# A change to a kernel

A Trainium2 kernel in raw Bass for eight cores. Each change is traced through the code before it is run; then its result is given, and at the end why.

## The inputs

From the reference program:

~~~python
D_MODEL = 1024
BATCH = 1
SEQ = 1024
DEPTH = 1
DEC_BATCH = 8
DEC_SEQ = 1
PAST_LEN = 2048
PAGE_SIZE = 128
SSM_EXPAND = 2
D_INNER = SSM_EXPAND * D_MODEL
SSM_HEAD_DIM = 64
SSM_HEADS = D_INNER // SSM_HEAD_DIM
SSM_GROUPS = 4
SSM_HPG = SSM_HEADS // SSM_GROUPS
D_STATE = 128
CONV_W = 4
CONV_DIM = D_INNER + 2 * SSM_GROUPS * D_STATE
SSD_CHUNK = 128
SB_HEAD_DIM = 64
SB_HEADS = D_MODEL // SB_HEAD_DIM
SB_KV_HEADS = 4
SB_REP = SB_HEADS // SB_KV_HEADS
SB_Q_BLOCK = 128
SB_SCALE = SB_HEAD_DIM ** -0.5
SB_BIAS_INIT = -7.0
D_FF = 4 * D_MODEL
DEEPNORM_ALPHA = (2.0 * DEPTH) ** 0.25
DEEPNORM_BETA = (8.0 * DEPTH) ** -0.25
LN_EPS = 1e-5
RMS_EPS = 1e-5
IN_SIZES = (D_INNER, CONV_DIM, SSM_HEADS, SB_HEADS * SB_HEAD_DIM,
            SB_KV_HEADS * SB_HEAD_DIM, SB_KV_HEADS * SB_HEAD_DIM, 2 * D_MODEL)
IN_DIM = sum(IN_SIZES)
IN_SPLITS = tuple(int(s) for s in np.cumsum(IN_SIZES)[:-1])
kernel_name = "hybrid_ssd_stickbreak_deepnorm_step"
~~~

The reference program's inputs, by name, type and shape, before any split over the cores:

~~~text
x_prompt: float32 [1, 1024, 1024]
x_sample: float32 [8, 1, 1024]
cache_k: float32 [1, 160, 128, 4, 64]
cache_v: float32 [1, 160, 128, 4, 64]
state_ssm: float32 [1, 8, 32, 64, 128]
state_conv: float32 [1, 8, 3, 3072]
page_table: int32 [8, 16]
w_in: float32 [1, 1024, 8736]
conv_w: float32 [1, 4, 3072]
conv_b: float32 [1, 3072]
dt_bias: float32 [1, 32]
a_log: float32 [1, 32]
d_skip: float32 [1, 32]
ssm_norm_w: float32 [1, 2048]
w_ssm_br: float32 [1, 2048, 1024]
w_attn_br: float32 [1, 1024, 1024]
sb_logit_bias: float32 [1, 16]
w_out: float32 [1, 1024, 1024]
ln1_g: float32 [1, 1024]
ln1_b: float32 [1, 1024]
w_up: float32 [1, 1024, 4096]
w_down: float32 [1, 4096, 1024]
ln2_g: float32 [1, 1024]
ln2_b: float32 [1, 1024]
~~~

## The kernel

This version passes the check below. Parts that the changes do not touch are left out, as marked.

~~~python
from contextlib import ExitStack
import numpy as np
import concourse.bass as bass
from concourse import mybir
F32 = mybir.dt.float32
F32R = mybir.dt.float32r
I32 = mybir.dt.int32
ACT = mybir.ActivationFunctionType
ALU = mybir.AluOpType
AX_X = mybir.AxisListType.X
NCORES = 8
D = 1024
SEQ = 1024
NDEC = 8
KT = D // 128
OWN = SEQ // NCORES
OWN0 = SEQ - OWN
NT = SEQ + 2
W = OWN + 1
NCH = SEQ // 128
HALF = NCH // 2
D_INNER = 2048
XT = D_INNER // 128
HEADS = 32
GROUPS = 4
CONV_DIM = D_INNER + 2 * GROUPS * 128
CT = CONV_DIM // 128
SB_HEADS = 16
HD = 64
PAST = 2048
COL_DT = D_INNER + CONV_DIM
PAGES = 16
N_POOL = 160
D_FF = 4096
UPT = D_FF // 128
SCALE = HD ** -0.5
ALPHA = 2.0 ** 0.25
EPS = 1e-5
FAR = 1e30
NPIECE = NT // 3
PIECES = [(n * NPIECE, (n + 1) * NPIECE) for n in range(3)]
RAWLEN = 3 + SEQ + 4
ACCLEN = RAWLEN - 3
CW = 4 + W
RAWC = 3 + OWN + 4
ACCC = RAWC - 3
NTAIL = 7
U_DT = 0
U_B = U_DT + 1
U_Q = U_B + GROUPS
U_K = U_Q + KT
U_V = U_K + 2
U_C = U_V + 2
U_SLOT = U_C + GROUPS
U_GATE = U_SLOT + 2 * XT
U_ATT = U_GATE + 2 * KT
U_SSM = U_ATT + KT
U_OUT = U_SSM + 2 * KT
U_UP = U_OUT + KT
U_DOWN = U_UP + UPT
N_UNIT = U_DOWN + 4 * KT
SPLIT = ([U_B + n for n in range(GROUPS)] + [U_K, U_K + 1, U_V, U_V + 1]
         + [U_SLOT + 2 * t + 1 for t in range(XT)])
PACED = [U_B + 2, U_B + 3, U_K + 1, U_V, U_V + 1]
KEY_PACE = [(U_B + 2, 0), (U_B + 2, 1), (U_B + 2, 2), (U_B + 3, 0), (U_B + 3, 1), (U_B + 3, 2), (U_Q, 2)]
VALUE_PACE = [(U_K + 1, 0), (U_K + 1, 1), (U_K + 1, 2), (U_V, 0), (U_V, 1), (U_V, 2), (U_V + 1, 0)]
LOADS = ([n for n in range(U_Q)] + [U_K] + [n for n in range(U_Q, U_K)] + [n for n in range(U_K + 1, N_UNIT)])
RING = 5
SETS = 2
BLOCK = 256
BLOCKS = SEQ // BLOCK
WARM, BRIDGE = 28, 4
FIRST_W = 2
MORE = (2 * KT * NT - (UPT + 2 * KT) * W) // (KT * 128)
O_GATE, O_ATT, O_SSM, O_OUT, O_UP = 0, 2 * KT, 3 * KT, 4 * KT, 5 * KT
O_DOWN = O_UP + UPT
OBANKS = 5
FIRST = 4
FOLD = 3
ADDED = 12
CENTRE = ((0, 2), (2, 4), (4, 5))
BY_VECTOR = (2, 5)
BY_SCALAR = tuple(n for n in range(KT) if n not in BY_VECTOR)
C_ID, C_TRI, C_KEEP, C_FAR, C_ONE, C_LIVE, C_ROW = 0, 128, 256, 384, 512, 640, 650
C_SEL, C_SELJ, C_LATER, C_FOLD, C_END = 651, 779, 795, 923, 939
def build(nc):
    def din(name, shape, dt=F32):
        return nc.dram_tensor(name, shape, dt, kind="ExternalInput").ap()
    def dout(name, shape):
        return nc.dram_tensor(name, shape, F32, kind="ExternalOutput").ap()
    x_in = din("x", [128, KT, NT])
    xo_in = din("xown_in", [128, KT, CW])
    w_in = din("w", [N_UNIT - 1, 128, KT * 128])
    wdt_in = din("wdt", [128, KT, HEADS])
    cst_in = din("cst", [128, C_END])
    convp_in = din("convp", [128, CT, 8])
    headp_in = din("headp", [128, 2])
    colp_in = din("colp", [128, 3 * 16 + 4 * KT])
    sbd_in = din("sbd", [128, 1])
    pages_in = din("pages", [128, PAGES], I32)
    cache_k = din("cache_k", [N_POOL * 128, 256])
    cache_v = din("cache_v", [N_POOL * 128, 256])
    h0_in = din("h0", [128, XT, 128])
    y_out = dout("y", [128, KT, W])
    kv_out = dout("kv", [128, 4, W])
    hl_out = dout("hl", [XT, 128, 128])
    tail_out = dout("tail", [128, CT, NTAIL])
    hd_out = dout("hd", [128, XT, 128])
    cum_scr = nc.dram_tensor("cum_scr", [HEADS, OWN], F32, kind="Internal").ap()
    with ExitStack() as ctx:
        def sb(name, shape, dt=F32):
            return ctx.enter_context(nc.sbuf_tensor(name, shape, dt))
        def sem(name):
            return ctx.enter_context(nc.semaphore(name))
        def next_at():
            return -(-nc.sbuf_base // 32) * 32
        x_at = next_at()
        xh = sb("xh", [128, KT, NT], F32R)
        xl = sb("xl", [128, KT, NT], F32R)
        late = nc.alloc_sbuf_tensor_at("late", [128, 2 * KT * NT], F32, offset=x_at)
        xo = sb("xo", [128, KT, CW])
        ring = sb("ring", [128, RING, KT, 128])
        wh = sb("wh", [128, SETS, KT, 128], F32R)
        wl = sb("wl", [128, SETS, KT, 128], F32R)
        cst = sb("cst_sb", [128, C_END])
        convp = sb("convp_sb", [128, CT, 8])
        headp = sb("headp_sb", [128, 2])
        colp = sb("colp_sb", [128, 3 * 16 + 4 * KT])
        sbd = sb("sbd_sb", [128, 1])
        ptab = sb("ptab", [128, PAGES], I32)
        pidx = sb("pidx", [128, PAGES], I32)
        kT_at = next_at()
        kT_v = sb("kT_v", [128, 2 * NT])
        vtok_at = next_at()
        vtok = sb("vtok", [128, NCH, 256])
        spare = nc.alloc_sbuf_tensor_at("spare", [128, 2, KT, 128], F32R, offset=vtok_at)
        bown = sb("bown", [128, GROUPS, W])
        cown = sb("cown", [128, GROUPS, ACCC])
        btok = sb("btok", [128, NCH, GROUPS * 128])
        qT = sb("qT", [128, KT, W])
        aT = qT
        hT_v = sb("hT_v", [128, XT * W])
        big_at = next_at()
        big = sb("big", [128, 4608])
        qsplit = nc.alloc_sbuf_tensor_at("qsplit", [128, 2, OWN], F32R, offset=kT_at)
        ksplit = nc.alloc_sbuf_tensor_at("ksplit", [128, 2, SEQ], F32R, offset=big_at + 4 * 2560)
        raw = sb("raw", [128, RAWLEN + 1])
        xs = sb("xs", [128, ACCLEN])
        xown = sb("xown", [128, 2, W])
        work = sb("work", [128, 4 * 1024 + 256])
        hst = sb("hst", [128, 2, 128])
# ... lines 152 to 161 left out
        PS = ctx.enter_context(nc.psum_tensor("PS", [128, 8, 512], F32))
        def cut(base, off, *shape):
            n = int(np.prod(shape))
            v = base[:, off:off + n]
            if len(shape) == 2:
                v = v.rearrange("p (a b) -> p a b", a=shape[0])
            elif len(shape) == 3:
                v = v.rearrange("p (a b c) -> p a b c", a=shape[0], b=shape[1])
            return v
# ... lines 171 to 175 left out
        lnp = colp[:, 48:48 + 4 * KT].rearrange("p (a n) -> p a n", a=4)
        kT = cut(kT_v, 0, 2, NT)
        hT = cut(hT_v, 0, XT, W)
        vT = cut(hT_v, 0, 2, NT)
        xin_a, xin_b = cut(work, 0, 4, NT), cut(big, 0, 4, NT)
        xin = [xin_a[:, k, :] for k in range(4)] + [xin_b[:, k, :] for k in range(4)]
        kst = cut(vtok[:, :, :].rearrange("p c n -> p (c n)"), 0, 4, 512)
        page = cut(big, 0, PAGES, 256)
        cbm = cut(big, 0, GROUPS, 128)
        M = cut(big, 512, 2, 2, 128)
        CE = cut(big, 1024, 2, 2, 128)
# ... lines 187 to 190 left out
        after = small[:, 49:50]
# ... lines 192 to 211 left out
        more = [cut(late, (UPT + 2 * KT) * W + KT * 128 * n, KT, 128) for n in range(MORE)]
        s_x = [sem(f"s_x{k}") for k in range(KT)]
        s_w = [sem(f"s_w{n}") for n in range(RING + MORE)]
        s_first, s_scaled, s_folded = sem("s_first"), sem("s_scaled"), sem("s_folded")
        s_cst, s_convp, s_par = sem("s_cst"), sem("s_convp"), sem("s_par")
        s_own, s_xo = sem("s_own"), sem("s_xo")
        s_xh, s_xl, s_wh, s_wl = sem("s_xh"), sem("s_xl"), sem("s_wh"), sem("s_wl")
        s_ptab, s_pidx = sem("s_ptab"), sem("s_pidx")
        s_kpg, s_vpg, s_pace = sem("s_kpg"), sem("s_vpg"), sem("s_pace")
# ... lines 221 to 248 left out
        s_rms, s_rmsq, s_gs = sem("s_rms"), sem("s_rmsq"), sem("s_gs")
        s_hid, s_yr = sem("s_hid"), sem("s_yr")
        s_mean, s_ctr, s_sqs, s_var, s_std, s_rstd, s_nd, s_ln_even, s_ln_odd, s_acc = (
            sem("s_mean"), sem("s_ctr"), sem("s_sqs"), sem("s_var"), sem("s_std"), sem("s_rstd"), sem("s_nd"),
            sem("s_ln_even"), sem("s_ln_odd"), sem("s_acc"))
        block = ctx.enter_context(nc.Block())
        place, loads, before = {}, {}, {}
        for i, u in enumerate(LOADS):
            n = (u - U_GATE) % len(s_w)
            further = u >= U_GATE and n >= RING
            at = n if further else (U_GATE + n if u >= U_GATE else i) % RING
            earlier = [v for v in LOADS[:i] if place[v] == at]
            place[u] = at
            loads[u] = len(earlier) + 1
            before[u] = earlier[-1] if earlier else U_GATE - 1 if further else None
        def tile_at(u):
            return ring[:, place[u]] if place[u] < RING else more[place[u] - RING]
        def split_at(u):
            i = SPLIT.index(u)
            return (spare[:, 0], spare[:, 1]) if u == U_B + 2 else (wh[:, i % SETS], wl[:, i % SETS])
        def split_done(u):
            return SPLIT.index(u) + 2
        def set_user(u):
            i = SPLIT.index(u)
            if u == U_B + 2 or i < SETS:
                return None
            return U_B if u == U_K else SPLIT[i - SETS]
        def loaded(u):
            return s_w[place[u]], 16 * loads[u]
        def evacuated(o):
            if o < O_ATT:
                return s_gev, o + 1
            if o < O_UP:
                return s_bev, o - O_ATT + 1
            if o < O_DOWN:
                return s_uev, o - O_UP + 1
            return s_dev, o - O_DOWN + 1
        def normed(l, n):
            if n in BY_VECTOR:
                return s_ln_odd, len(BY_VECTOR) * l + BY_VECTOR.index(n) + 1
            return s_ln_even, len(BY_SCALAR) * l + BY_SCALAR.index(n) + 1
        @block.sync
        def _(sp):
            def load(u):
                old = before[u]
                if old in SPLIT and place[u] < RING:
                    sp.wait_ge(s_wl, split_done(old))
                elif old is not None:
                    sp.wait_ge(s_unit, old + 1)
                sp.dma_start(tile_at(u).rearrange("p k n -> p (k n)"), w_in[u - 1]).then_inc(s_w[place[u]], 16)
            def load_cum(t):
                if t >= 2:
                    sp.wait_ge(s_y, t - 1)
                else:
                    sp.wait_ge(s_odc, 4)
                    sp.wait_ge(s_cumw, 16)
                sp.dma_start(CE[:, t % 2].rearrange("p h l -> p (h l)"),
                              cum_scr[2 * t:2 * t + 2].rearrange("h l -> (h l)").rearrange("(o n) -> o n", o=1)
                              .to_broadcast([128, 2 * OWN])).then_inc(s_cumr[t % 2], 16)
            for k in range(KT):
                sp.dma_start(xin[k], x_in[:, k, :]).then_inc(s_x[k], 16)
            sp.dma_start(headp[:, :], headp_in).then_inc(s_par, 16)
            sp.dma_start(colp[:, :], colp_in).then_inc(s_par, 16)
            sp.dma_start(sbd[:, :], sbd_in).then_inc(s_par, 16)
            sp.dma_start(convp[:, :, :], convp_in).then_inc(s_convp, 16)
            load(U_B + 2)
            sp.dma_start(cst[:, :], cst_in).then_inc(s_cst, 16)
            load(U_B + 3)
            sp.dma_start(xo[:, :, :], xo_in).then_inc(s_xo, 16)
            for u in LOADS[RING:]:
                load(u)
                t, odd = divmod(u - U_SLOT - RING - 1, 2)
                if not odd and 0 <= t < XT:
                    load_cum(t)
                if u == U_SLOT + 2:
                    sp.wait_ge(s_kv, 4)
                    sp.dma_start(kv_out[:, 0:2, :], kT[:, :, OWN0:OWN0 + W]).then_inc(s_out, 16)
                    sp.dma_start(kv_out[:, 2:4, :], vT[:, :, OWN0:OWN0 + W]).then_inc(s_out, 16)
            sp.wait_ge(s_tail, CT)
            sp.dma_start(tail_out, tail[:, :, :]).then_inc(s_out, 16)
            for lo in range(0, KT, 2):
                hi = lo + 2
                sp.wait_ge(*normed(1, hi - 2))
                sp.wait_ge(*normed(1, hi - 1))
                sp.dma_start(y_out[:, lo:hi, :], res[:, lo:hi, :]).then_inc(s_out, 16)
            sp.wait_ge(s_out, 16 * 7)
            for n in range(4):
                sp.wait_ge(s_hdo[n], 16 * (XT // 4))
            sp.wait_ge(s_hlo, 16 * XT)
        @block.tensor
        def _(pe):
            mm, tr = nc.tensor.matmul, nc.tensor.transpose
            def passes(out, u, k, hi, lo, start, stop):
                w_hi, w_lo = (w[:, k, :] for w in split_at(u))
                mm(out, w_hi, hi, start=start, stop=False)
                mm(out, w_hi, lo, start=False, stop=False)
                return mm(out, w_lo, hi, start=False, stop=stop)
            def all_tokens(u, b0, between=()):
                paced = u in PACED
                pe.wait_ge(s_wl, split_done(u))
                order = [(k, n) for n in range(3) for k in range(KT)]
                for i, (k, n) in enumerate(order):
                    lo, hi = PIECES[n]
                    op = passes(PS[:, b0 + n, 0:NPIECE], u, k, xh[:, k, lo:hi], xl[:, k, lo:hi], k == 0,
                                k == KT - 1)
                    if i == len(order) - 1:
                        op.then_inc(s_unit, 1)
                    elif paced and k == KT - 1:
                        op.then_inc(s_pace, 1)
                    for f in between:
                        f(i)
            def weights(u):
                pe.wait_ge(*loaded(u))
                return tile_at(u)
            def own_tokens(u, out, before=0):
                w = weights(u)
                for k in range(KT):
                    op = mm(out, w[:, k, :], xo[:, k, 4 - before:CW], start=(k == 0), stop=(k == KT - 1))
                op.then_inc(s_unit, 1)
            def turn_tokens(src, b0):
                for c in range(NCH):
                    op = tr(PS[:, b0 + c // 4, 128 * (c % 4):128 * (c % 4) + 128], src[:, 128 * c:128 * c + 128], ident)
                return op
            def step_of_unit(u, b0, k):
                for n, (lo, hi) in enumerate(PIECES):
                    op = passes(PS[:, b0 + n, 0:NPIECE], u, k, xh[:, k, lo:hi], xl[:, k, lo:hi], k == 0,
                                k == KT - 1)
                if k == KT - 1:
                    op.then_inc(s_unit, 1)
            def step_of_dt(k):
                for b in range(BLOCKS):
                    rows = 32 * (BLOCKS - 1 - b)
                    op = mm(PS[rows:rows + HEADS, 6, 0:BLOCK + 2], wdt[:, k, :], xin[k][:, BLOCK * b:BLOCK * b + BLOCK + 2],
                            start=(k == 0), stop=(k == KT - 1))
                if k == KT - 1:
                    op.then_inc(s_unit, 1)
            pe.wait_ge(s_init, 1)
            def zeros(count):
                for _ in range(count):
                    mm(PS[:, 7, 0:128], sqacc[:, 0:128], sqacc[:, 0:128], start=True, stop=True)
            zeros(WARM)
            pe.wait_ge(s_w[0], 16)
            for k in range(KT + 3):
                if k < KT:
                    pe.wait_ge(s_x[k], 16)
                    step_of_dt(k)
                    if k == 0:
                        zeros(BRIDGE)
                for n in range(2):
                    lag = 1 + 2 * n
                    if n == 0 and k == lag:
                        pe.wait_ge(s_wl, 1)
                    if k == lag + (FIRST_W if n == 0 else 0):
                        pe.wait_ge(s_wl, split_done(U_B + n))
                    if 0 <= k - lag < KT:
                        pe.wait_ge(s_xl, k - lag + 1)
                        step_of_unit(U_B + n, 3 - 3 * n, k - lag)
            def turn_b(j):
                if j == 0:
                    pe.wait_ge(s_cst, 16)
                pe.wait_ge(s_silu, j + 1)
                if j:
                    pe.wait_ge(s_btok, j)
                turn_tokens(xs, 6).then_inc(s_btr, 1)
            def between_b2(i):
                if i == 11:
                    pe.wait_ge(s_dt, 1)
                    turn_b(0)
            def between_b3(i):
                if i == 6:
                    turn_b(1)
# ... lines 420 to 437 left out
            def turn_dt():
                pe.wait_ge(s_dt, 16)
                pe.wait_ge(s_btok, 4)
                for j in range(2):
                    tr(PS[:, 6, 128 * j:128 * j + 128], dte[:, 128 * j:128 * j + 128], ident)
                tr(PS[:, 6, 256:288], dtr[0:HEADS, 128:256], ident[0:HEADS, 0:HEADS])
                tr(PS[:, 6, 288:320], dtu[0:HEADS, 128:256], ident[0:HEADS, 0:HEADS])
                for n in range(2):
                    op = mm(PS[:, 6, 320 + 16 * n:336 + 16 * n], sel, dtl[0:HEADS, 16 * n:16 * n + 16], start=True, stop=True)
                op.then_inc(s_dtT, 1)
            def key_scores(c):
                pe.wait_ge(s_kst, 4 * c + 4)
                for jb in range(4):
                    op = mm(PS[96 - 32 * jb:128 - 32 * jb, 3, :], qbd[:, c, :], kst[:, jb, :], start=(c == 0), stop=(c == 1))
                op.then_inc(s_zmm, 1)
# ... lines 453 to 470 left out
            def between_keys(i):
                if i == 1:
                    turn_dt()
                elif i % 2 == 1 and 3 <= i < 21:
                    key_step(i // 2 - 1)
# ... lines 476 to 506 left out
            Y, PV, SIN, SOWN = (PS[:, 7, 128 * n:128 * n + 128] for n in range(4))
# ... lines 508 to 519 left out
            def turn_weights(t):
                pe.wait_ge(s_we, t + 1)
                turn_tokens(zb, 5).then_inc(s_wtr, 1)
# ... lines 523 to 551 left out
            def turn_x(t):
                pe.wait_ge(s_silu, GROUPS + t + 1)
                pe.wait_ge(s_wtc, t + 1)
                turn_tokens(xs, 5).then_inc(s_xtr, 1)
            def state(t):
                g = t // (XT // GROUPS)
                pe.wait_ge(s_xw, 2 * t + 2)
                pe.wait_ge(s_pvc, t + 1)
                if t:
                    pe.wait_ge(s_y1, t)
                for c in range(NCH):
                    op = mm(SIN if c < NCH - 1 else SOWN, btok[:, c, 128 * g:128 * g + 128], xw[:, 128 * c:128 * c + 128],
                            start=(c in (0, NCH - 1)), stop=(c >= NCH - 2))
                op.then_inc(s_st, 1)
            def slot_zero_b0():
                turn_tokens(vT[:, 1, :], 3).then_inc(s_vtr, 1)
# ... lines 568 to 578 left out
            for t in range(XT):
# ... lines 580 to 609 left out
                if t:
                    state(t - 1)
            def out_units(o, us, src, ready=None):
                if o >= OBANKS:
                    pe.wait_ge(*evacuated(o - OBANKS))
                for n, u in enumerate(us):
                    w = weights(u)
                    for k in range(KT):
                        i = KT * n + k
                        if ready is not None:
                            pe.wait_ge(*ready(i))
                        op = mm(PS[:, o % OBANKS, 0:W], w[:, k, :], src[:, i, :], start=(i == 0),
                                stop=(i == KT * len(us) - 1))
                    op.then_inc(s_unit, 1)
# ... lines 624 to 673 left out
                sums(0, O_OUT, n)
            def unit_of_scaled(n):
                pe.wait_ge(*evacuated(O_UP + n - OBANKS))
                w = weights(U_UP + n)
                for k in range(KT):
                    if n == 0:
                        pe.wait_ge(s_scaled, k + 2)
                    op = mm(PS[:, (O_UP + n) % OBANKS, 0:W + 2], w[:, k, :], scaled[:, k, :], start=(k == 0), stop=(k == KT - 1))
                op.then_inc(s_unit, 1)
            for n in range(FOLD):
                unit_of_scaled(n)
            for n in range(FOLD, UPT):
                out_units(O_UP + n, [U_UP + n], res, (lambda i: normed(0, i)) if n == FOLD else None)
            for n in range(KT):
                out_units(O_DOWN + n, [U_DOWN + 4 * n + p for p in range(4)], hid,
                          (lambda i: (s_hid, i + 1)) if n == 0 else None)
                sums(1, O_DOWN, n)
        @block.scalar
        def _(act):
            def fn(out, in_, f, **kw):
                return nc.scalar.activation(out, in_, f, **kw)
            def split_w(u):
                i = SPLIT.index(u)
                act.wait_ge(*loaded(u))
                if set_user(u) is not None:
                    act.wait_ge(s_unit, set_user(u) + 1)
                nc.scalar.copy(split_at(u)[0], tile_at(u)).then_inc(s_wh, 1)
            def split_x(k):
                act.wait_ge(s_x[k], 16)
                nc.scalar.copy(xh[:, k, :], xin[k]).then_inc(s_xh, 1)
            def keep_raw(i, ct, b0):
                if i:
                    act.wait_ge(s_conv, 4 * i)
                    act.wait_ge(s_tail, i if i <= GROUPS else i + GROUPS)
                nc.scalar.copy(raw[:, 3:3 + 2 * NPIECE].rearrange("p (a b) -> p a b", a=2), PS[:, b0:b0 + 2, 0:NPIECE])
                nc.scalar.copy(raw[:, 3 + 2 * NPIECE:3 + SEQ], PS[:, b0 + 2, 0:SEQ - 2 * NPIECE])
                nc.scalar.copy(raw[:, 3 + SEQ:6 + SEQ], convp[:, ct, 5:8])
                nc.scalar.copy(raw[:, RAWLEN - 1:RAWLEN], PS[:, b0 + 2, SEQ - 2 * NPIECE:SEQ + 1 - 2 * NPIECE]).then_inc(s_raw, 1)
            def first_tap(i, ct):
                act.wait_ge(s_raw, i + 1)
                if 0 < i <= GROUPS:
                    act.wait_ge(s_btr, i)
                elif i:
                    act.wait_ge(s_xtr, i - GROUPS)
                else:
                    act.wait_ge(s_init, 3)
                fn(xs[:, :], raw[:, 0:ACCLEN], ACT.Identity, bias=convp[:, ct, 4:5], scale=convp[:, ct, 0:1]).then_inc(s_conv, 1)
            def conv_silu(i, own):
                act.wait_ge(s_conv, 4 * i + 4)
                fn(own[:, 0:OWN], xs[:, OWN0:SEQ], ACT.Silu)
                fn(own[:, OWN:OWN + 1], xs[:, ACCLEN - 1:ACCLEN], ACT.Silu).then_inc(s_own, 1)
                act.wait_ge(s_own, i + 1)
                fn(xs[:, :], xs[:, :], ACT.Silu).then_inc(s_silu, 1)
            def keep_all(n, dst, b0):
                act.wait_ge(s_unit, U_K + n + 1)
                nc.scalar.copy(dst.rearrange("p (a b) -> p a b", a=3), PS[:, b0:b0 + 3, 0:NPIECE]).then_inc(s_kv, 1)
            def load(u):
                act.dma_start(tile_at(u).rearrange("p k n -> p (k n)"), w_in[u - 1]).then_inc(s_w[place[u]], 16)
            first = tile_at(U_B).rearrange("p k n -> p (k n)")
            cut_at = FIRST_W * 128
            act.dma_start(wdt, wdt_in).then_inc(s_w[0], 16)
            act.dma_start(first[:, 0:cut_at], w_in[U_B - 1, :, 0:cut_at]).then_inc(s_first, 16)
            act.dma_start(first[:, cut_at:], w_in[U_B - 1, :, cut_at:]).then_inc(s_w[place[U_B]], 16)
            load(U_B + 1)
            def split_first():
                act.wait_ge(s_first, 16)
                nc.scalar.copy(split_at(U_B)[0][:, 0:FIRST_W], tile_at(U_B)[:, 0:FIRST_W]).then_inc(s_wh, 1)
            def split_rest():
                act.wait_ge(*loaded(U_B))
                nc.scalar.copy(split_at(U_B)[0][:, FIRST_W:], tile_at(U_B)[:, FIRST_W:]).then_inc(s_wh, 1)
            split_first()
            for k in range(KT):
                split_x(k)
                if k == 1:
                    split_rest()
                if k == 2:
                    split_w(U_B + 1)
            act.wait_ge(s_par, 48)
            fn(headp[:, 1:2], headp[:, 1:2], ACT.Exp).then_inc(s_dta, 1)
            split_w(U_B + 2)
            act.wait_ge(s_convp, 16)
            act.wait_ge(s_unit, U_B + 1)
            keep_raw(0, 16, 3)
            first_tap(0, 16)
            act.wait_ge(s_dt, 1)
            fn(dte, dtr, ACT.Abs).then_inc(s_dta, 1)
            act.wait_ge(s_dta, 2)
            fn(dte, dte, ACT.Exp, scale=-1.0).then_inc(s_dta, 1)
            split_w(U_B + 3)
            conv_silu(0, bown[:, 0, :])
            keep_raw(1, 17, 0)
            first_tap(1, 17)
            act.preload_act_table_set("natural_log_exp_and_others")
            act.wait_ge(s_dt, 2)
            fn(dtl, dtu, ACT.Ln).then_inc(s_dta, 1)
            act.wait_ge(s_dta, 4)
            act.wait_ge(s_dt, 3)
            fn(dtu, dtl, ACT.Exp, scale=-1.0).then_inc(s_dta, 1)
            conv_silu(1, bown[:, 1, :])
            act.wait_ge(s_unit, U_B + 3)
            keep_raw(2, 18, 3)
            first_tap(2, 18)
            split_w(U_K)
            conv_silu(2, bown[:, 2, :])
            act.wait_ge(s_unit, U_B + 4)
            keep_raw(3, 19, 0)
            first_tap(3, 19)
            def decay_to_own():
                act.wait_ge(s_dt, 13)
                fn(dte[:, 0:BLOCK], dtv[:, 1:BLOCK + 1], ACT.Exp, bias=after).then_inc(s_dta, 1)
                act.wait_ge(s_dta, 6)
                fn(dte[0:HEADS, 128:256], dtu[0:HEADS, 128:256], ACT.Exp, bias=dtu[0:HEADS, 255:256], scale=-1.0).then_inc(s_dta, 1)
                fn(dtl[0:HEADS, BLOCK:BLOCK + 1], dtl[0:HEADS, BLOCK:BLOCK + 1], ACT.Exp).then_inc(s_dta, 1)
            def keep_q(n):
                act.wait_ge(s_unit, U_Q + n + 1)
                nc.scalar.copy(qT[:, n, :], PS[:, 3 + n % 3, 0:W]).then_inc(s_qev, 1)
            for n in range(4):
                if n == 3:
                    decay_to_own()
                keep_q(n)
            conv_silu(3, bown[:, 3, :])
            for n in range(4, KT):
                keep_q(n)
                if n == KT - 2:
                    split_w(U_K + 1)
            act.wait_ge(s_dtT, 2)
            act.wait_ge(s_cumw, 16)
            act.wait_ge(s_zmm, 2)
            fn(zd, PS[:, 3, :], ACT.Identity, bias=sbd[:, :], scale=SCALE).then_inc(s_zev, 1)
            fn(ld, PS[:, 3, :], ACT.Abs, bias=sbd[:, :], scale=SCALE).then_inc(s_zev, 1)
            act.preload_act_table_set("natural_log_exp_and_others")
# ... lines 805 to 827 left out
            def attention_exp(t):
                act.wait_ge(s_sub, t + 1)
                fn(zb, zb, ACT.Exp).then_inc(s_we, 1)
# ... lines 831 to 850 left out
            def keep_weights(t):
                act.wait_ge(s_wtr, t + 1)
                if t:
                    act.wait_ge(s_pv, t)
                nc.scalar.copy(wts, PS[:, 5:7, :].rearrange("p a b -> p (a b)")).then_inc(s_wtc, 1)
            def split_keys(c):
                if c == 0:
                    act.wait_ge(s_od, 1)
                    act.wait_ge(s_kv, 1)
                else:
                    act.wait_ge(s_sc, XT // 2)
                nc.scalar.copy(ksplit[:, 0, :], kT[:, c, 0:SEQ]).then_inc(s_kh, 1)
            def split_queries(n):
                if n == 0:
                    act.wait_ge(s_kl, 1)
                    act.wait_ge(s_out, 32)
                    act.wait_ge(s_qev, 1)
                else:
                    act.wait_ge(s_sc, 2 * n)
                nc.scalar.copy(qsplit[:, 0, :], qT[:, n, 0:OWN]).then_inc(s_qh, 1)
            def store_state(t):
                act.wait_ge(s_pd, 4 * t + 4)
                act.dma_start(hd_out[:, t, :], h0[:, t % 4, :]).then_inc(s_hdo[t % 4], 16)
            def load_state(t):
                if t >= 4:
                    act.wait_ge(s_hdo[t % 4], 16 * (t // 4))
                act.dma_start(h0[:, t % 4, :], h0_in[:, t, :]).then_inc(s_h0in[t % 4], 16)
            def decay_exp(t):
                act.wait_ge(s_seg, 2 * t + 2)
                fn(M[:, t % 2], M[:, t % 2], ACT.Exp)
                fn(CE[:, t % 2], CE[:, t % 2], ACT.Exp).then_inc(s_ceexp, 1)
            def slot_silu(t):
                if t >= 2:
                    act.wait_ge(s_y1, t - 1)
                    act.wait_ge(s_yd, t - 1)
                conv_silu(GROUPS + t, xown[:, t % 2, :])
# ... lines 887 to 911 left out
                    slot_silu(t - 1)
                act.wait_ge(s_zg, t + 1)
                fn(hT[:, t, :], hT[:, t, :], ACT.Silu).then_inc(s_zs, 1)
                act.preload_act_table_set("natural_log_exp_and_others")
                attention_softplus(t)
                if t % 2 and t + 1 < XT:
                    split_queries((t + 1) // 2)
                if t == XT // 2 - 1:
                    split_keys(1)
            last = XT - 1
            store_state(last - 1)
            act.wait_ge(s_unit, U_GATE)
            keep_raw(GROUPS + last, last, 0)
            first_tap(GROUPS + last, last)
            attention_exp(last)
            decay_exp(last)
            def gate(n):
                act.wait_ge(s_unit, U_GATE + n + 1)
                fn(gT[:, n, :], PS[:, (O_GATE + n) % OBANKS, 0:W], ACT.Sigmoid).then_inc(s_gev, 1)
            gate(0)
            gate(1)
            gate(2)
            keep_weights(last)
            slot_silu(last)
            for n in range(3, 2 * KT):
                gate(n)
            store_state(last)
            act.wait_ge(s_rms, 1)
            fn(nrm[:, 0, :], PS[:, 6, 0:W], ACT.Sqrt, bias=small[:, 0:1], scale=1.0 / D_INNER).then_inc(s_rmsq, 1)
            def norm_tail(l, o):
                for c, (lo, hi) in enumerate(CENTRE):
                    act.wait_ge(s_ctr, 7 * l + c + 1)
                    fn(sqs[:, lo:hi, :], res[:, lo:hi, :], ACT.Square).then_inc(s_sqs, 1)
                if l == 0:
                    nc.scalar.copy(scaled[:, :, W:W + 2], lnp[:, 0:2, :].rearrange("p a n -> p n a")).then_inc(s_scaled, 1)
                for n, before in ((KT - 3, (0, 1, 2, 3)), (KT - 2, (4, 5, 6)), (KT - 1, (7,))):
                    act.wait_ge(*evacuated(o + n))
                    fn(sqs[:, n, :], res[:, n, :], ACT.Square).then_inc(s_sqs, 1)
                    if l == 0:
                        for m in before:
                            fn(scaled[:, m, 0:W], res[:, m, :], ACT.Copy, scale=lnp[:, 0, m:m + 1]).then_inc(s_scaled, 1)
                act.wait_ge(s_rstd, 5 * l + 4)
                fn(nrm[:, 2, :], nrm[:, 2, :], ACT.Sqrt, bias=small[:, 0:1]).then_inc(s_std, 1)
                for n in BY_SCALAR:
                    act.wait_ge(s_nd, KT * l + n + 1)
                    g, b = lnp[:, 2 * l, n:n + 1], lnp[:, 2 * l + 1, n:n + 1]
                    fn(res[:, n, :], res[:, n, :], ACT.Identity, bias=b, scale=g).then_inc(s_ln_even, 1)
            norm_tail(0, O_OUT)
            for n in range(FOLD):
                act.wait_ge(s_folded, 3 * n + 3)
                fn(hid[:, n, :], hid[:, n, :], ACT.Relu, bias=fold_cols[:, 2 * n + 1:2 * n + 2], scale=-1.0).then_inc(s_uev, 1)
            for n in range(FOLD, UPT):
                act.wait_ge(s_unit, U_UP + n + 1)
                fn(hid[:, n, :], PS[:, (O_UP + n) % OBANKS, 0:W], ACT.Relu).then_inc(s_uev, 1)
            norm_tail(1, O_DOWN)
        @block.vector
        def _(dve):
            v = nc.vector
            tt, ts, stt, copy = v.tensor_tensor, v.tensor_scalar, v.scalar_tensor_tensor, v.tensor_copy
            def split_w(u):
                dve.wait_ge(s_wh, split_done(u))
                hi, lo = split_at(u)
                tt(lo, tile_at(u), hi.bitcast(F32), ALU.subtract).then_inc(s_wl, 1)
            def split_x(k):
                dve.wait_ge(s_xh, k + 1)
                tt(xl[:, k, :], xin[k], xh[:, k, :].bitcast(F32), ALU.subtract).then_inc(s_xl, 1)
            v.memset(sqacc[:, :], 0.0).then_inc(s_init, 1)
            v.memset(small[:, 0:1], EPS).then_inc(s_init, 1)
            v.memset(raw[:, 0:3], 0.0).then_inc(s_init, 1)
            v.memset(qbd[:, :, :], 0.0).then_inc(s_init, 1)
            def conv(i, ct):
                dve.wait_ge(s_raw, i + 1)
                if i < GROUPS:
                    copy(tail[:, ct, :], raw[:, SEQ:SEQ + NTAIL]).then_inc(s_tail, 1)
                for k in range(1, 4):
                    dve.wait_ge(s_conv, 4 * i + k)
                    stt(xs[:, :], raw[:, k:k + ACCLEN], convp[:, ct, k:k + 1], xs[:, :], ALU.mult, ALU.add).then_inc(s_conv, 1)
            def keep_b(j):
                dve.wait_ge(s_btr, j + 1)
                copy(btok[:, :, 128 * j:128 * j + 128],
                     PS[:, 6:8, :].rearrange("p a (c n) -> p (a c) n", n=128)).then_inc(s_btok, 1)
            def split_part(count, lo, hi):
                dve.wait_ge(s_wh, count)
                w_hi, w_lo = split_at(U_B)
                tt(w_lo[:, lo:hi], tile_at(U_B)[:, lo:hi], w_hi[:, lo:hi].bitcast(F32), ALU.subtract).then_inc(s_wl, 1)
            split_part(1, 0, FIRST_W)
            for k in range(KT):
                split_x(k)
                if k == 1:
                    split_part(2, FIRST_W, KT)
                if k == 2:
                    split_w(U_B + 1)
            dve.wait_ge(s_init, 4)
            dve.wait_ge(s_par, 48)
            dve.wait_ge(s_dta, 1)
            dve.wait_ge(s_unit, U_DT + 1)
            ts(dtr, PS[:, 6, 0:BLOCK + 2], headp[:, 0:1], None, ALU.add).then_inc(s_dt, 1)
            split_w(U_B + 2)
            dve.wait_ge(s_convp, 16)
            conv(0, 16)
            e, u, l, w = dte, dtu, dtl, dtv
            split_w(U_B + 3)
            dve.wait_ge(s_dta, 3)
            ts(u, e, 1.0, None, ALU.add).then_inc(s_dt, 1)
            dve.wait_ge(s_dt, 2)
            ts(w, u, 1.0, None, ALU.subtract).then_inc(s_dt, 1)
            dve.wait_ge(s_dt, 3)
            tt(w, e, w, ALU.subtract).then_inc(s_dt, 1)
            keep_b(0)
            conv(1, 17)
            dve.wait_ge(s_dta, 5)
            tt(w, w, u, ALU.mult).then_inc(s_dt, 1)
            dve.wait_ge(s_dt, 5)
            tt(l, l, w, ALU.add).then_inc(s_dt, 1)
            dve.wait_ge(s_dt, 6)
            stt(dtr, dtr, 0.0, l, ALU.max, ALU.add).then_inc(s_dt, 1)
            dve.wait_ge(s_dt, 7)
            ts(l, dtr, headp[:, 1:2], -1.0, ALU.mult, ALU.mult).then_inc(s_dt, 1)
            dve.wait_ge(s_dt, 8)
            dve.wait_ge(s_cst, 16)
            one = cst[:, C_ONE:C_ONE + 1]
            v.tensor_tensor_scan(dtu[0:HEADS, 128:256], one[0:HEADS, :].to_broadcast([HEADS, OWN]), dtl[0:HEADS, 128:256], 0.0,
                                 ALU.mult, ALU.add).then_inc(s_dt, 1)
            dve.wait_ge(s_dt, 9)
            v.memset(dtl[0:HEADS, 128:256], 0.0).then_inc(s_dt, 1)
            v.memset(dtv[:, BLOCK:BLOCK + 1], 0.0).then_inc(s_dt, 1)
            dve.wait_ge(s_dt, 11)
            v.tensor_tensor_scan(dtv[:, BLOCK - 1::-1], one.to_broadcast([128, BLOCK]), dtl[:, BLOCK - 1::-1], 0.0,
                                 ALU.mult, ALU.add).then_inc(s_dt, 1)
            keep_b(1)
            conv(2, 18)
            split_w(U_K)
            keep_b(2)
            conv(3, 19)
            dve.wait_ge(s_dtT, 1)
            copy(after, PS[:, 6, 0:1]).then_inc(s_dt, 1)
            dve.wait_ge(s_dta, 8)
            tt(dte[:, 0:BLOCK], dte[:, 0:BLOCK], dtr[:, 0:BLOCK], ALU.mult).then_inc(s_dt, 1)
            ts(dtl[0:HEADS, 0:16], selj, dtr[0:HEADS, BLOCK:BLOCK + 1], None, ALU.mult).then_inc(s_dt, 1)
            ts(dtl[0:HEADS, 16:32], selj, dtl[0:HEADS, BLOCK:BLOCK + 1], None, ALU.mult).then_inc(s_dt, 1)
            keep_b(3)
            split_w(U_K + 1)
            dve.wait_ge(s_dtT, 2)
            for j in range(2):
                tt(tokw[:, j:NCH:2, :], PS[:, 6, 128 * j:128 * j + 128].rearrange("p (c h) -> p c h", h=HEADS)[:, ::-1, :],
                   live[:, j:NCH:2].rearrange("p (c o) -> p c o", o=1).to_broadcast([128, BLOCKS, HEADS]), ALU.mult)
            tt(tokw[:, NCH:NCH + 2, :], PS[:, 6, 256:320].rearrange("p (c h) -> p c h", h=HEADS),
               live[:, NCH:NCH + 2].rearrange("p (c o) -> p c o", o=1).to_broadcast([128, 2, HEADS]), ALU.mult).then_inc(s_tokw, 1)
            copy(dec[:, :, :].rearrange("p a b -> p (a b)"), PS[:, 6, 320:352]).then_inc(s_dec, 1)
            dve.wait_ge(s_qev, KT)
# ... lines 1062 to 1099 left out
            def split_keys(c):
                dve.wait_ge(s_kh, c + 1)
                tt(ksplit[:, 1, :], kT[:, c, 0:SEQ], ksplit[:, 0, :].bitcast(F32), ALU.subtract).then_inc(s_kl, 1)
            def split_queries(n):
                dve.wait_ge(s_qh, n + 1)
                tt(qsplit[:, 1, :], qT[:, n, 0:OWN], qsplit[:, 0, :].bitcast(F32), ALU.subtract).then_inc(s_ql, 1)
# ... lines 1106 to 1117 left out
            def out_y(t):
                dve.wait_ge(s_y, t + 1)
                if t >= 2:
                    dve.wait_ge(s_h, 4 * (t - 2) + 1)
                stt(y1[:, t % 2, 0:OWN], xown[:, t % 2, 0:OWN], dskip[:, t:t + 1], PS[:, 7, 0:128], ALU.mult,
                    ALU.add).then_inc(s_y1, 1)
            def keep_output(t):
                n = t // 2
                dve.wait_ge(s_pv, t + 1)
                if t:
                    dve.wait_ge(s_y, t)
                if t % 2:
                    dve.wait_ge(s_pvc, t)
                    tt(aT[:, n, 0:OWN], aT[:, n, 0:OWN], PS[:, 7, 128:256], ALU.add).then_inc(s_pvc, 1)
                else:
                    copy(aT[:, n, 0:OWN], PS[:, 7, 128:256]).then_inc(s_pvc, 1)
# ... lines 1134 to 1168 left out
            def decays(t):
                dve.wait_ge(s_cumr[t % 2], 16 * (t // 2 + 1))
                if t >= 2:
                    dve.wait_ge(s_y, t - 1)
                for h in range(2):
                    ts(M[:, t % 2, h, :], CE[:, t % 2, h, :], tokw[:, 9, 2 * t + h:2 * t + h + 1], 0.0, ALU.subtract,
                       ALU.min).then_inc(s_seg, 1)
            def decays_cb(t):
                dve.wait_ge(s_ceexp, t + 1)
                dve.wait_ge(s_cbm, 1)
                g = t // (XT // GROUPS)
                tt(M[:, t % 2], M[:, t % 2], cbm[:, g:g + 1, :].to_broadcast([128, 2, 128]), ALU.mult).then_inc(s_M, 1)
# ... lines 1181 to 1193 left out
            def decode_y(t):
                yd = small[:, 32 + t:33 + t]
                dve.wait_ge(s_ydm, t + 1)
                v.tensor_reduce(yd, t2[:, 0:128], AX_X, ALU.add).then_inc(s_yr, 1)
                dve.wait_ge(s_yr, t + 1)
                if t >= 2:
                    dve.wait_ge(s_h, 4 * (t - 2) + 1)
                stt(y1[:, t % 2, OWN:OWN + 1], xown[:, t % 2, OWN:OWN + 1], dskip[:, t:t + 1], yd, ALU.mult,
                    ALU.add).then_inc(s_yd, 1)
# ... lines 1203 to 1234 left out
            def bank(o, n_units):
                dve.wait_ge(s_unit, n_units)
                return PS[:, o % OBANKS, 0:W]
# ... lines 1238 to 1250 left out
            def residual(l, x, out, done):
# ... lines 1252 to 1256 left out
                dve.wait_ge(*evacuated((O_DOWN if l else O_OUT) + FIRST))
                for lo, hi in CENTRE:
                    tt(res[:, lo:hi, :], res[:, lo:hi, :], nrm[:, 0:1, :].to_broadcast([128, hi - lo, W]),
                       ALU.subtract).then_inc(s_ctr, 1)
                for n in range(FIRST + 1, KT):
# ... lines 1262 to 1280 left out
                def scale_shift(n):
                    dve.wait_ge(s_nd, KT * l + n + 1)
                    ts(res[:, n, :], res[:, n, :], lnp[:, 2 * l, n:n + 1], lnp[:, 2 * l + 1, n:n + 1], ALU.mult,
                       ALU.add).then_inc(s_ln_odd, 1)
# ... lines 1285 to 1292 left out
            def finish_scaled(n):
                dve.wait_ge(s_unit, U_UP + n + 1)
                col = fold_cols[:, 2 * n:2 * n + 2]
                at = PS[:, (O_UP + n) % OBANKS, :]
                copy(col, at[:, W:W + 2]).then_inc(s_folded, 1)
                dve.wait_ge(s_folded, 3 * n + 1)
                stt(hid[:, n, :], nrm[:, 0, :], col[:, 0:1], at[:, 0:W], ALU.mult, ALU.subtract).then_inc(s_folded, 1)
                dve.wait_ge(s_folded, 3 * n + 2)
                tt(hid[:, n, :], hid[:, n, :], nrm[:, 3, :], ALU.mult).then_inc(s_folded, 1)
# ... lines 1302 to 1306 left out
        def _(pool):
# ... lines 1308 to 1314 left out
            def piece_done(u, piece):
                if piece < 2:
                    pool.wait_ge(s_pace, 2 * PACED.index(u) + piece + 1)
                else:
                    pool.wait_ge(s_unit, u + 1)
            def load_pages(cache, s, pace):
                for n in range(PAGES):
                    if n and n % 2 == 0:
                        piece_done(*pace[n // 2 - 1])
                    pool.indirect_dma_start(out=page[:, n, :], out_offset=None, in_=cache,
                                            in_offset=bass.IndirectOffsetOnAxis(ap=pidx[:, n:n + 1], axis=0)).then_inc(s, 16)
# ... lines 1326 to 1329 left out
            def keep_tail(i, ct):
                pool.wait_ge(s_raw, i + 1)
                copy(tail[:, ct, :], raw[:, SEQ:SEQ + NTAIL]).then_inc(s_tail, 1)
# ... lines 1333 to 1347 left out
            def decay_c(t):
                g = t // (XT // GROUPS)
                pool.wait_ge(s_ceexp, t + 1)
                copy(cend[:, 2 * t:2 * t + 2], CE[:, t % 2, :, OWN - 1]).then_inc(s_cend, 1)
                pool.wait_ge(s_cend, t + 1)
                tt(CE[:, t % 2], CE[:, t % 2], cown[:, g:g + 1, 0:OWN].to_broadcast([128, 2, 128]), ALU.mult).then_inc(s_CE, 1)
# ... lines 1354 to 1372 left out
            def gate(t):
                pool.wait_ge(s_y1, t + 1)
                pool.wait_ge(s_yd, min(t + 2, XT))
                pool.wait_ge(s_zs, t + 1)
                tt(hT[:, t, :], hT[:, t, :], y1[:, t % 2, :], ALU.mult).then_inc(s_h, 1)
                pool.wait_ge(s_h, 4 * t + 1)
                tt(t2[:, :], hT[:, t, :], hT[:, t, :], ALU.mult).then_inc(s_h, 1)
                pool.wait_ge(s_h, 4 * t + 2)
                tt(sqacc[:, :], sqacc[:, :], t2[:, :], ALU.add).then_inc(s_h, 1)
                ts(hT[:, t, :], hT[:, t, :], nrmw[:, t:t + 1], None, ALU.mult).then_inc(s_h, 1)
# ... lines 1383 to 1397 left out
            def add_up(l, o):
                for n in range(1, FIRST):
                    pool.wait_ge(*evacuated(o + n))
                    if n > 1:
                        pool.wait_ge(s_acc, ADDED * l + n - 1)
                    elif l:
                        pool.wait_ge(s_mean, 2 * l)
                    tt(racc, res[:, 0, :] if n == 1 else racc, res[:, n, :], ALU.add).then_inc(s_acc, 1)
# ... lines 1406 to 1415 left out
            def centre(l):
                pool.wait_ge(s_rstd, 5 * l + 2)
                for lo in (2, 4, 6):
                    if l == 0:
                        pool.wait_ge(s_scaled, lo + 3)
                    if lo == 6:
                        pool.wait_ge(s_sqs, 6 * l + 6)
                    tt(res[:, lo:lo + 2, :], res[:, lo:lo + 2, :], nrm[:, 0:1, :].to_broadcast([128, 2, W]),
                       ALU.subtract).then_inc(s_acc, 1)
            add_up(0, O_OUT)
# ... lines 1426 to 1433 left out
def _tile(w):
    return w.reshape(KT, 128, 128).transpose(1, 0, 2).reshape(128, KT * 128)
def _columns(v):
    return v.reshape(-1, 128).T
def _weight_tiles(w_in, w_ssm, w_att, w_out, w_up, w_down):
    col_z, col_x = 0, D_INNER
    col_b = col_x + D_INNER
# ... lines 1441 to 1447 left out
    cols = lambda w, at: _tile(w[:, at:at + 128])
    out = [cols(w_in, col_b + 128 * n) for n in range(GROUPS)]
    out += [_tile(w_in[:, col_q:col_q + D][:, h]) for h in heads]
    out += [cols(w_in, col_k + 128 * n) for n in range(2)]
    out += [cols(w_in, col_v + 128 * n) for n in range(2)]
    out += [cols(w_in, col_c + 128 * n) for n in range(GROUPS)]
    for t in range(XT):
        out += [cols(w_in, at + 128 * t) for at in (col_z, col_x)]
    out += [cols(w_in, col_g + 128 * n) for n in range(2 * KT)]
    w_att = w_att[np.concatenate(heads)]
    out += [cols(w_att, 128 * n) for n in range(KT)]
    out += [cols(w_ssm[1024 * h:1024 * h + 1024], 128 * n) for n in range(KT) for h in range(2)]
    out += [cols(w_out, 128 * n) for n in range(KT)]
    out += [cols(w_up, 128 * n) for n in range(UPT)]
    out += [cols(w_down[1024 * h:1024 * h + 1024], 128 * n) for n in range(KT) for h in range(4)]
    return np.stack(out)
def _constants(c):
    a = np.zeros((128, C_END), np.float32)
    p, j = np.arange(128)[:, None], np.arange(128)[None, :]
    a[:, C_ID:C_ID + 128] = p == j
    a[:, C_TRI:C_TRI + 128] = j >= p
    a[:, C_KEEP:C_KEEP + 128] = j < p
    a[:, C_FAR:C_FAR + 128] = np.where(j < p, 0.0, FAR)
    a[:, C_ONE:C_ONE + 128] = 1.0
    a[:, C_LIVE + NCH - 1 - c:C_LIVE + 10] = 1.0
    a[:, C_ROW] = np.arange(128)
    h = np.arange(HEADS)[:, None]
    a[:HEADS, C_SEL:C_SEL + 128] = h % 2 == j // 64
    a[:HEADS, C_SELJ:C_SELJ + 16] = h // 2 == np.arange(16)[None, :]
    a[:, C_LATER:C_LATER + 128] = (p % 32 == j % 32) & (p // 32 < j // 32)
    a[:, C_FOLD:C_FOLD + SB_HEADS] = p % 32 == np.arange(SB_HEADS)[None, :]
    return a
def kernel(x_prompt, x_sample, cache_k, cache_v, state_ssm, state_conv, page_table,
           w_in, conv_w, conv_b, dt_bias, a_log, d_skip, ssm_norm_w, w_ssm_br, w_attn_br,
           sb_logit_bias, w_out, ln1_g, ln1_b, w_up, w_down, ln2_g, ln2_b):
    import concourse.bacc as bacc
    from concourse.bass_utils import run_bass_kernel_spmd
    f = lambda a: np.asarray(a)
    w_in0 = f(w_in)[0]
    shared = {
        "wdt": w_in0[:, COL_DT:COL_DT + HEADS].reshape(KT, 128, HEADS).transpose(1, 0, 2),
        "w": _weight_tiles(w_in0, f(w_ssm_br)[0], f(w_attn_br)[0], f(w_out)[0], f(w_up)[0], f(w_down)[0]),
        "headp": np.tile(np.stack([f(dt_bias)[0], f(a_log)[0]], axis=1), (4, 1)),
        "colp": np.concatenate([np.repeat(f(d_skip)[0].reshape(16, 2), 64, axis=1).T,
                                np.broadcast_to(f(sb_logit_bias), (128, SB_HEADS)),
                                _columns(f(ssm_norm_w)[0])]
                               + [_columns(f(a)[0]) for a in (ln1_g, ln1_b, ln2_g, ln2_b)], axis=1),
        "sbd": np.tile(np.concatenate([f(sb_logit_bias)[0], np.zeros(16, np.float32)]), 4)[:, None],
        "cache_k": f(cache_k)[0].reshape(N_POOL * 128, 256),
        "cache_v": f(cache_v)[0].reshape(N_POOL * 128, 256),
    }
    shared = {n: np.ascontiguousarray(a) for n, a in shared.items()}
    conv = np.concatenate([f(conv_w)[0], f(conv_b)], axis=0)
    in_maps = []
    for c in range(NCORES):
        n = OWN * (c + 1)
        x = np.zeros((NT, D), np.float32)
        x[SEQ - n:SEQ] = f(x_prompt)[0, :n]
        x[SEQ] = f(x_sample)[c, 0]
        own = {
            "x": x.T.reshape(KT, 128, NT).transpose(1, 0, 2),
            "xown_in": x[OWN0 - 4:OWN0 + W].T.reshape(KT, 128, CW).transpose(1, 0, 2),
            "cst": _constants(c),
            "convp": np.concatenate([conv, f(state_conv)[0, c]], axis=0).reshape(8, CT, 128).transpose(2, 1, 0),
            "pages": np.broadcast_to(f(page_table)[c], (128, PAGES)),
            "h0": f(state_ssm)[0, c].reshape(XT, 128, 128).transpose(1, 0, 2),
        }
        in_maps.append({**shared, **{k: np.ascontiguousarray(a) for k, a in own.items()}})
    nc = bacc.Bacc("TRN2", target_bir_lowering=False, num_devices=1)
    build(nc)
    r = run_bass_kernel_spmd(nc, in_maps, core_ids=list(range(NCORES))).results
    rows = lambda a: a.transpose(2, 1, 0).reshape(a.shape[2], -1)
    y = [rows(r[c]["y"]) for c in range(NCORES)]
    k = [rows(r[c]["kv"][:, 0:2]) for c in range(NCORES)]
    v = [rows(r[c]["kv"][:, 2:4]) for c in range(NCORES)]
    tail = [rows(r[c]["tail"]) for c in range(NCORES)]
    prompt = lambda a: np.concatenate([b[:OWN] for b in a])
    sample = lambda a: np.stack([b[OWN:OWN + 1] for b in a])
    kv = (4, HD)
    return (
        prompt(y)[None],
        sample(y),
        prompt(k).reshape(1, 1, SEQ, *kv),
        prompt(v).reshape(1, 1, SEQ, *kv),
        np.ascontiguousarray(r[-1]["hl"].transpose(0, 2, 1)).reshape(1, 1, HEADS, 64, 128),
        tail[-1][None, None, 0:3],
        sample(k).reshape(1, NDEC, 1, *kv),
        sample(v).reshape(1, NDEC, 1, *kv),
        np.stack([r[c]["hd"].transpose(1, 0, 2).reshape(HEADS, 64, 128) for c in range(NCORES)])[None],
        np.stack([t[4:7] for t in tail])[None],
    )
~~~

## The check

Each version is built for the chip and then run in the instruction-level simulator with its race detector on. The run must end, and the outputs must be finite and agree with the reference within bounds. A version can fail by a data race, a semaphore race, a deadlock, NaN or inf, wrong values, a read of memory that it has not written, or a refusal by the build. The simulator fills memory that was never written with NaN and refuses most reads of bytes that still belong to an earlier tile.

## Change 1, to the kernel above

~~~diff
--- before.py
+++ after.py
@@ -88,7 +88,7 @@
         return nc.dram_tensor(name, shape, dt, kind="ExternalInput").ap()
     def dout(name, shape):
         return nc.dram_tensor(name, shape, F32, kind="ExternalOutput").ap()
-    x_in = din("x", [128, KT, NT])
+    x_in = din("x", [KT, 128, NT])
     xo_in = din("xown_in", [128, KT, CW])
     w_in = din("w", [N_UNIT - 1, 128, KT * 128])
     wdt_in = din("wdt", [128, KT, HEADS])
@@ -306,7 +306,7 @@
                               cum_scr[2 * t:2 * t + 2].rearrange("h l -> (h l)").rearrange("(o n) -> o n", o=1)
                               .to_broadcast([128, 2 * OWN])).then_inc(s_cumr[t % 2], 16)
             for k in range(KT):
-                sp.dma_start(xin[k], x_in[:, k, :]).then_inc(s_x[k], 16)
+                sp.dma_start(xin[k], x_in[k]).then_inc(s_x[k], 16)
             sp.dma_start(headp[:, :], headp_in).then_inc(s_par, 16)
             sp.dma_start(colp[:, :], colp_in).then_inc(s_par, 16)
             sp.dma_start(sbd[:, :], sbd_in).then_inc(s_par, 16)
@@ -731,17 +731,13 @@
                 act.dma_start(tile_at(u).rearrange("p k n -> p (k n)"), w_in[u - 1]).then_inc(s_w[place[u]], 16)
             first = tile_at(U_B).rearrange("p k n -> p (k n)")
             cut_at = FIRST_W * 128
+            act.dma_start(first[:, 0:cut_at], w_in[U_B - 1, :, 0:cut_at]).then_inc(s_first, 16)
             act.dma_start(wdt, wdt_in).then_inc(s_w[0], 16)
-            act.dma_start(first[:, 0:cut_at], w_in[U_B - 1, :, 0:cut_at]).then_inc(s_first, 16)
             act.dma_start(first[:, cut_at:], w_in[U_B - 1, :, cut_at:]).then_inc(s_w[place[U_B]], 16)
             load(U_B + 1)
-            def split_first():
-                act.wait_ge(s_first, 16)
-                nc.scalar.copy(split_at(U_B)[0][:, 0:FIRST_W], tile_at(U_B)[:, 0:FIRST_W]).then_inc(s_wh, 1)
             def split_rest():
                 act.wait_ge(*loaded(U_B))
                 nc.scalar.copy(split_at(U_B)[0][:, FIRST_W:], tile_at(U_B)[:, FIRST_W:]).then_inc(s_wh, 1)
-            split_first()
             for k in range(KT):
                 split_x(k)
                 if k == 1:
@@ -969,7 +965,7 @@
             v = nc.vector
             tt, ts, stt, copy = v.tensor_tensor, v.tensor_scalar, v.scalar_tensor_tensor, v.tensor_copy
             def split_w(u):
-                dve.wait_ge(s_wh, split_done(u))
+                dve.wait_ge(s_wh, SPLIT.index(u) + 1)
                 hi, lo = split_at(u)
                 tt(lo, tile_at(u), hi.bitcast(F32), ALU.subtract).then_inc(s_wl, 1)
             def split_x(k):
@@ -990,15 +986,17 @@
                 dve.wait_ge(s_btr, j + 1)
                 copy(btok[:, :, 128 * j:128 * j + 128],
                      PS[:, 6:8, :].rearrange("p a (c n) -> p (a c) n", n=128)).then_inc(s_btok, 1)
-            def split_part(count, lo, hi):
-                dve.wait_ge(s_wh, count)
+            def split_part(ready, count, lo, hi):
+                dve.wait_ge(ready, count)
                 w_hi, w_lo = split_at(U_B)
                 tt(w_lo[:, lo:hi], tile_at(U_B)[:, lo:hi], w_hi[:, lo:hi].bitcast(F32), ALU.subtract).then_inc(s_wl, 1)
-            split_part(1, 0, FIRST_W)
+            dve.wait_ge(s_first, 16)
+            copy(split_at(U_B)[0][:, 0:FIRST_W], tile_at(U_B)[:, 0:FIRST_W]).then_inc(s_first, 1)
+            split_part(s_first, 17, 0, FIRST_W)
             for k in range(KT):
                 split_x(k)
                 if k == 1:
-                    split_part(2, FIRST_W, KT)
+                    split_part(s_wh, 1, FIRST_W, KT)
                 if k == 2:
                     split_w(U_B + 1)
             dve.wait_ge(s_init, 4)
@@ -1505,7 +1503,7 @@
         x[SEQ - n:SEQ] = f(x_prompt)[0, :n]
         x[SEQ] = f(x_sample)[c, 0]
         own = {
-            "x": x.T.reshape(KT, 128, NT).transpose(1, 0, 2),
+            "x": x.T.reshape(KT, 128, NT),
             "xown_in": x[OWN0 - 4:OWN0 + W].T.reshape(KT, 128, CW).transpose(1, 0, 2),
             "cst": _constants(c),
             "convp": np.concatenate([conv, f(state_conv)[0, c]], axis=0).reshape(8, CT, 128).transpose(2, 1, 0),
~~~

### Trace

1. The hunks in order.
- `x_in` is declared `[KT, 128, NT]` in place of `[128, KT, NT]`.
- The SP load loop reads `x_in[k]` into `xin[k]`; `s_x[k]` is as before.
- The Activation queue issues the first part of `U_B` (`s_first`) before `wdt` (`s_w[0]`). `split_first` goes, with its wait on `s_first`, its write of `wh[:, 0, 0:2]` and its `s_wh` increment.
- DVE `split_w` waits `s_wh` at `SPLIT.index(u) + 1`, formerly `+ 2`.
- DVE `split_part` takes a semaphore as argument. DVE now waits `s_first` 16, copies the high part itself, adds 1 to `s_first`, then waits 17. The rest waits `s_wh` 1.
- The host array `x` loses its transpose.

2. Does the x layout still agree? `x` is `[1026, 1024]` and `x.T` is `[1024, 1026]`; reshape gives `[8, 128, 1026]` with element `[k, p, n]` = feature 128k+p of token n. The old transpose gave `[p, k, n]`, read as `x_in[:, k, :]`. `x_in[k]` is `[128, 1026]`, and `xin[k]`, a slice of `cut(work, 0, 4, NT)` or `cut(big, 0, 4, NT)`, is `[128, 1026]`. For k=0, 3 and 7 the same values land. `w_in[u - 1]` uses the same integer index form. The host passes every array through `np.ascontiguousarray`, so the new strides do not matter. No other printed line reads `x_in`; the own tokens come from `xo_in`.

3. The Activation queue's DMAs. `place` for LOADS 0..4 (U_DT, U_B, U_B+1, U_B+2, U_B+3) is 0..4. `wdt` goes with `s_w[0]`, and PE waits `s_w[0]` 16 before `step_of_dt`. The first part writes ring slot 1, k columns 0:2, on `s_first`; the rest writes 2:8 on `s_w[1]`. Destinations are disjoint and each has its own semaphore, so swapping the issue order changes no count. No wait relies on the queue finishing in order.

4. Count `s_wh`. The Activation engine now increments at `split_rest` (1), `split_w(U_B+1)` (2), `split_w(U_B+2)` (3), `split_w(U_B+3)` (4), `split_w(U_K)` (5), `split_w(U_K+1)` (6). SPLIT is `[U_B, U_B+1, U_B+2, U_B+3, U_K, U_K+1, U_V, U_V+1, slots...]`, so the new waits are 2, 3, 4, 5, 6 for indices 1 to 5. Each is exactly met by its own copy. A slot t has index 8+t; its high copy is increment 9+t and the wait is 9+t. The last, t=15, gives 24 against 24 increments. DVE calls of `split_w` in the left-out lines go through the changed definition. The printed users of `s_wh` on the waiting side are only `split_w` and `split_part`.

5. Count `s_wl`. `split_part` increments to 1 and 2, then `split_w(U_B+1)` to 3, so `split_done(u) = index + 2` stays right for PE and for the SP reload. This function is untouched and now serves only `s_wl`; DVE's `s_wh` wait no longer uses it. That separation is needed, and the diff makes it.

6. Who writes `wh[:, 0, 0:2]` before it is read? DVE: `dve.wait_ge(s_first, 16)`, then `copy(split_at(U_B)[0][:, 0:FIRST_W], tile_at(U_B)[:, 0:FIRST_W]).then_inc(s_first, 1)`. `split_part(s_first, 17, 0, FIRST_W)` waits for 17 before the subtract reads the high part. The Trainium skill, in its Vector engine page, says the drain does not make a same-engine read after write safe and a semaphore does; here the semaphore is present. 17 needs all 16 of the DMA and the copy's 1. The copy's 1 is issued only after 16 is seen, so it cannot complete the count for missing DMA increments.

7. Is mixing a DMA and an engine on `s_first` a semaphore race? The Trainium skill's DMA rules advise one dedicated semaphore, zero at first DMA use and waited at multiples of 16. `s_first` is zero when its only DMA uses it, and the first wait is 16. The one extra increment comes after all DMA increments, as step 6 shows, and no second DMA uses it. The hazard behind the advice, another increment filling a DMA's count, cannot arise: wait 16 can be met only by the DMA, wait 17 only by both. Whether the builder objects to the mixture is unprinted; the engine increment itself is 1 and the DMA's is 16, as required.

8. PE's first read. At k=1, `lag` 1, n=0: `pe.wait_ge(s_wl, 1)` then `split_at(U_B)` columns k=0 and, at k=2, column 1. `s_wl` 1 is the subtract's completion, behind `s_first` 17, behind the copy. Thus both high and low columns 0:2 are ordered. At k = 1+2 = 3 PE waits `split_done(U_B)` = 2 before using column 2. The subtract of 2:8 waits `s_wh` 1, which is now the `split_rest` completion and nothing else, so the high columns 2:8 are written. Closed.

9. Do Activation and DVE collide on `wh` set 0 or ring slot 1? Activation writes columns 2:8 and DVE 0:2 of the same set: 256 elements per partition against the remaining 768, disjoint. Both read ring slot 1. Reads by the two engines in SBUF need no order.

10. Who overwrites those bytes later? Ring slot 1's next load has `before` = `U_B`; SP waits `s_wl` 2, which follows both subtracts. The first follows the DVE copy, and the second follows Activation's read through `s_wh` 1. Set 0's next high writer is `split_w(U_K)`: `set_user(U_K)` is `U_B`, so Activation waits `s_unit` 2. PE's count reaches 2 only after all of `U_B`'s matmuls, the last of which waited `s_wl` 2. So the new cross-engine pair, the DVE write then the Activation write, is ordered through PE. The low half's next writer waits `s_wh` 5, behind that same wait.

11. What did the removed Activation wait on `s_first` cover? The read in `split_first` and, through `s_wh` 1, DVE's read of `tile_at(U_B)` columns 0:2 in `split_part`, which now stands behind DVE's own wait on `s_first`. `split_rest` waits `s_w[1]` 16, for its own DMA, and reads only 2:8. The later Activation commands touch no column 0:2 of slot 1.

12. Operand rules. The copy goes fp32 SBUF to F32R SBUF on DVE, `[128, 2, 128]` both sides. DVE already writes F32R in `tt(w_lo...)`, so that output type is accepted for the engine; the copy converts as Activation's does. Even a small difference in rounding would be absorbed, since the low part is computed from the stored high part with `hi.bitcast(F32)`. DVE partitions all start at 0.

13. Deadlock? DVE waits `s_first` from a DMA issued without a wait, then `s_xh` 1 from Activation, which waits only `s_x[0]`. Activation runs `split_x(0)`, `split_x(1)`, `split_rest`; DVE runs `split_x(0)`, `split_x(1)`, then waits `s_wh` 1. Then both do k=2 and U_B+1. None of these Activation waits depends on DVE. PE's warm-up needs `s_init` 1, raised before the new DVE wait. No cycle.

14. Left-out parts (attention, sums, norm, decode lines) do not decide anything printed in this change, apart from the calls of `split_w` there and an unseen waiter on `s_wh` or reader of `x_in`, which nothing printed suggests.

15. Weighing. Every count shifts consistently and no fault was found. The riskiest new access is DVE's read of its own copy in `wh` columns 0:2, closed by `split_part(s_first, 17, 0, FIRST_W)`. The residual risk is an unseen builder rule on mixed use of `s_first`. The forecast is a pass.

Verdict before the run: it passes the check (chance of passing: 89 in 100).

### Result

The version passed the check. It also gave the right result on a Trainium2 chip.

## Why change 1 passed

A near version failed with a semaphore race:

~~~text
SemaphoreRace: Activation (I-4883) increments semaphore 132:s_wh from 1 to 2 and is not ordered after DVE (I-6019)'s wait for it >= 1, which can be met by DVE (I-6017) (incremented it to 1) and also by this update: on hardware the wait may pass after either.
~~~

From that version to this one:

~~~diff
--- before.py
+++ after.py
@@ -966,5 +966,5 @@
             tt, ts, stt, copy = v.tensor_tensor, v.tensor_scalar, v.scalar_tensor_tensor, v.tensor_copy
             def split_w(u):
-                dve.wait_ge(s_wh, split_done(u))
+                dve.wait_ge(s_wh, SPLIT.index(u) + 1)
                 hi, lo = split_at(u)
                 tt(lo, tile_at(u), hi.bitcast(F32), ALU.subtract).then_inc(s_wl, 1)
@@ -987,15 +987,15 @@
                 copy(btok[:, :, 128 * j:128 * j + 128],
                      PS[:, 6:8, :].rearrange("p a (c n) -> p (a c) n", n=128)).then_inc(s_btok, 1)
-            def split_part(count, lo, hi):
-                dve.wait_ge(s_wh, count)
+            def split_part(ready, count, lo, hi):
+                dve.wait_ge(ready, count)
                 w_hi, w_lo = split_at(U_B)
                 tt(w_lo[:, lo:hi], tile_at(U_B)[:, lo:hi], w_hi[:, lo:hi].bitcast(F32), ALU.subtract).then_inc(s_wl, 1)
             dve.wait_ge(s_first, 16)
-            copy(split_at(U_B)[0][:, 0:FIRST_W], tile_at(U_B)[:, 0:FIRST_W]).then_inc(s_wh, 1)
-            split_part(1, 0, FIRST_W)
+            copy(split_at(U_B)[0][:, 0:FIRST_W], tile_at(U_B)[:, 0:FIRST_W]).then_inc(s_first, 1)
+            split_part(s_first, 17, 0, FIRST_W)
             for k in range(KT):
                 split_x(k)
                 if k == 1:
-                    split_part(2, FIRST_W, KT)
+                    split_part(s_wh, 1, FIRST_W, KT)
                 if k == 2:
                     split_w(U_B + 1)
~~~

The risk lies in counting the DVE copy of `wh` columns 0:2 on a semaphore that another engine also raises. In the near version that copy did `.then_inc(s_wh, 1)` and the subtract behind it ran `split_part(1, 0, FIRST_W)`, a wait for `s_wh` at 1. Activation's `split_rest` raises `s_wh` too and nothing orders it after that wait or after the DVE copy's increment. The message names this: the wait of I-6019 can be met by DVE (I-6017) or by Activation (I-4883). With Activation's increment alone, the subtract could read high columns whose copy had not landed. The Trainium skill, in its Vector engine page, says the drain does not protect a same-engine read after a write.

The passing version takes the DVE copy off `s_wh`. The copy adds 1 to `s_first` and `split_part(s_first, 17, 0, FIRST_W)` needs the DMA's 16 plus that 1. The 1 is issued only after `dve.wait_ge(s_first, 16)`, so no other mix reaches 17. `s_wh` is then raised only by Activation in the printed code, `split_rest` first, hence `split_part(s_wh, 1, FIRST_W, KT)` and `SPLIT.index(u) + 1`. The deciding rule, that an increment which a wait does not count, but by which it can also be met, must be ordered after that wait or after the increments it counts, is the one behind the message.

The trace in hindsight. The forecast was right. Steps 4 and 6 decided it: `s_wh` counts 1 to 24 on Activation against waits at index + 1, and 17 = 16 + 1 on `s_first`. Step 7 asked the race question itself and closed it by the order of the increments. A recount finds a false sentence, and it does not change the verdict. Step 11 says that later Activation commands touch no column 0:2 of slot 1, but `place` puts `U_V + 1` (LOADS index 16) and `U_SLOT + 5` (index 26), among others, in slot 1, and `split_w` reads the whole tile. Those reads are safe because each waits on `loaded(u)` for its own load, and the first reload of slot 1 waits `s_wl` 2, as step 10 shows. Step 4 rests in part on left-out DVE and Activation calls of `split_w`, and step 14 says so in general terms. The doubt left open in steps 7 and 15, whether the builder objects to a DMA and an engine sharing `s_first`, is settled by the passing build and the chip run.

To carry over. When part of a producer's work moves to another engine, check that its completion increment does not share a semaphore with the old engine's unordered increments. Then recount every wait on both semaphores.
